# A change to a kernel

A Trainium2 kernel in raw Bass. Each change is traced through the code before it is run; then its result is given, and at the end why.

## The inputs

From the reference program:

~~~python
D_MODEL = 1024
BATCH = 1
SEQ = 1024
DEPTH = 2
CTX_LEN = 256
GRID_W = 64
N_MIXERS = 2
N_HEADS = 16
N_KV_HEADS = 4
HEAD_DIM = D_MODEL // N_HEADS
GROUP = N_HEADS // N_KV_HEADS
Q_WIDTH = N_HEADS * HEAD_DIM
KV_WIDTH = N_KV_HEADS * HEAD_DIM
WINDOW = 128
Q_BLOCK = 128
ROPE_BASE = 10000.0
AXIS_ROT = HEAD_DIM // 2
F_GROUPS = 4
N_EXPERTS = 64
TOP_K = 8
N_EXPERT_GROUPS = 8
TOPK_GROUPS = 4
EXPERT_FF = D_MODEL // 4
SHARED_FF = D_MODEL // 4
ROUTED_SCALE = 2.5
MOE_BLOCK = 128
N_ATTN_LAYERS = (DEPTH + N_MIXERS - 1) // N_MIXERS
N_FNET_LAYERS = DEPTH // N_MIXERS
DEEPNORM_ALPHA = (2.0 * DEPTH) ** 0.25
DEEPNORM_BETA = (8.0 * DEPTH) ** -0.25
LN_EPS = 1e-5
MOD_EPS = 1e-6
kernel_name = "hybrid_swa_fnet_moe_diffusion_trunk"
_drawn_inputs = setup_inputs
def setup_inputs(seed: int = 0) -> dict:
    key = jax.random.key(seed)
    ks = jax.random.split(key, 20)
    f32 = jnp.float32
    D = D_MODEL
    def nrm(k, shape, s):
        return jax.random.normal(k, shape, f32) * s
    qkv_col_scale = jnp.concatenate([jnp.ones((Q_WIDTH + KV_WIDTH,), f32),
                                     jnp.full((KV_WIDTH,), DEEPNORM_BETA, f32)])
    return {
        "x": nrm(ks[0], (BATCH, SEQ, D), 1.0),
        "c": nrm(ks[1], (BATCH, D), 1.0),
        "ctx": nrm(ks[2], (BATCH, CTX_LEN, D), 1.0),
        "c_ctx": nrm(ks[3], (D,), 1.0),
        "w_ada": nrm(ks[4], (DEPTH, D, 6 * D), D ** -0.5),
        "b_ada": nrm(ks[5], (DEPTH, 6 * D), 0.02),
        "ln_g": 1.0 + nrm(ks[6], (DEPTH, 2, D), 0.02),
        "ln_b": nrm(ks[7], (DEPTH, 2, D), 0.02),
        "attn_w_qkv": nrm(ks[8], (N_ATTN_LAYERS, D, Q_WIDTH + 2 * KV_WIDTH), D ** -0.5) * qkv_col_scale,
        "attn_w_o": nrm(ks[9], (N_ATTN_LAYERS, Q_WIDTH, D), Q_WIDTH ** -0.5 * DEEPNORM_BETA),
        "attn_sinks": nrm(ks[10], (N_ATTN_LAYERS, N_HEADS), 0.5),
        "fnet_w": nrm(ks[11], (N_FNET_LAYERS, D, D), D ** -0.5 * DEEPNORM_BETA),
        "router_w": nrm(ks[12], (DEPTH, D, N_EXPERTS), D ** -0.5),
        "router_bias": nrm(ks[13], (DEPTH, N_EXPERTS), 0.01),
        "exp_w_gate": nrm(ks[14], (DEPTH, N_EXPERTS, D, EXPERT_FF), D ** -0.5),
        "exp_w_up": nrm(ks[15], (DEPTH, N_EXPERTS, D, EXPERT_FF), D ** -0.5),
        "exp_w_down": nrm(ks[16], (DEPTH, N_EXPERTS, EXPERT_FF, D), EXPERT_FF ** -0.5 * DEEPNORM_BETA),
        "sh_w_gate": nrm(ks[17], (DEPTH, D, SHARED_FF), D ** -0.5),
        "sh_w_up": nrm(ks[18], (DEPTH, D, SHARED_FF), D ** -0.5),
        "sh_w_down": nrm(ks[19], (DEPTH, SHARED_FF, D), SHARED_FF ** -0.5 * DEEPNORM_BETA),
    }
def setup_inputs(seed=0):
    import zlib
    import numpy as np
    out = dict(_drawn_inputs(seed))
    spreads = {}
    factors = {'attn_sinks': 8.0}
    for name, (base, spread) in spreads.items():
        noise = np.random.default_rng([zlib.crc32(name.encode()), seed]).standard_normal(out[name].shape)
        drawn = base * np.exp(spread * noise) if base else spread * noise
        out[name] = __import__('jax').numpy.asarray(drawn.astype(out[name].dtype))
    for name, factor in factors.items():
        out[name] = (out[name] * factor).astype(out[name].dtype)
    return out
~~~

## The kernel

This version passes the check below. Parts that the changes do not touch are left out, as marked.

~~~python
from contextlib import ExitStack
import numpy as np
import concourse.bass as bass
from concourse import mybir
F32 = mybir.dt.float32
BF16 = mybir.dt.bfloat16
I32 = mybir.dt.int32
U32 = mybir.dt.uint32
ALU = mybir.AluOpType
ACT = mybir.ActivationFunctionType
AX = mybir.AxisListType.X
ds = bass.ds
P = 128
D = 1024
SEQ = 1024
CTX = 256
KT = D // P
NT = SEQ // P
CT = CTX // P
HEADS, KV_HEADS, HD = 16, 4, 64
# ... lines 21 to 27 left out
DEPTH = 2
ALPHA = (2.0 * DEPTH) ** 0.25
LN_EPS, MOD_EPS = 1e-5, 1e-6
FG = 4
FGW = D // FG
RING = 4
# ... lines 34 to 47 left out
YROWS = SEQ + P
DUMMY = SEQ
TABLE = 256
KSLOTS = NT + 2 + CT
CHUNK = 512
class Links:
    def __init__(self, eng, sem, base=0):
        self.eng, self.sem, self.base, self.n = eng, sem, base, 0
# ... lines 56 to 84 left out
    first, last = {}, {}
# ... lines 86 to 102 left out
def constants():
# ... lines 104 to 112 left out
    before = np.where(p[:, None] <= p[None, :], 0, gone)
    after = np.where(p[None, :] <= p[:, None], 0, gone)
    mask = np.stack([before, 0 * before, after], 1)
# ... lines 116 to 135 left out
        turns, _, last = schedule(l)
# ... lines 137 to 140 left out
    return {
# ... lines 142 to 152 left out
        "slots": np.tile((np.arange(9)[:, None] * P + p[None, :]).reshape(1, -1).astype(f), (P, 1)),
# ... lines 154 to 156 left out
def trunk(nc, A, out):
    dram = lambda name, shape, dt=F32: nc.dram_tensor(name, shape, dt).ap()
    q_dram = dram("qT_scratch", [NT, P, KT * P])
    u_dram = dram("u_scratch", [SEQ + P, D])
    y_dram = [dram(f"y_scratch{l}", [2 * YROWS, D]) for l in range(DEPTH)]
# ... lines 162 to 164 left out
    with ExitStack() as whole:
# ... lines 166 to 169 left out
            def sb(name, shape, dt=F32):
                return ctx.enter_context(nc.sbuf_tensor(name + tag, shape, dt))
            def ps(name, shape, dt=F32):
                return ctx.enter_context(nc.psum_tensor(name + tag, shape, dt))
            def sem(name):
                made.append(nc.alloc_semaphore(name + tag))
                return made[-1]
# ... lines 177 to 183 left out
        sb, _, sem = pools(whole)
# ... lines 185 to 190 left out
        shift1, scale1, gate1, shift2, scale2, gate2 = (mod[:, i * D:(i + 1) * D] for i in range(6))
# ... lines 192 to 197 stand in the diff
                sp.dma_start(mod[:, 0:2 * D], acc_dram[:, 0]).then_inc(early_sum_in, 16)
# ... lines 199 to 204 stand in the diff
                        rstd=sb("rstd", [P, 1]), asked=sem("var_ready"), ready=sem("root_ready"))
# ... lines 206 to 233 left out
        def project_qkv(kT, v, modc, mask, sink):
# ... lines 235 to 238 left out
            HALF = WIDE // 2
            LATER = len(ROUNDS) * KT * 2
            with ExitStack() as ctx:
# ... lines 242 to 245 left out
                uT = sb("uT", [P, KT, P])
# ... lines 247 to 252 left out
                spare = sb("ada_w", [P, 3, HALF])
# ... lines 254 to 262 left out
                stage = qk[:, 0:2 * CHUNK].rearrange("p (v c) -> p v c", v=2)
                psT = ps("psT", [P, KT, P])
# ... lines 265 to 279 left out
                own, mod_own, rope_own = sem("ada_own"), sem("mod_own"), sem("rope_own")
                u_done, uT_mm, uT_done = sem("u_done"), sem("uT_mm"), sem("uT_done")
# ... lines 282 to 298 left out
                with nc.Block(no_gpsimd_drain=True) as block:
# ... lines 300 to 362 left out
                    def _(dve):
# ... lines 364 to 392 left out
                        def rotate(s, t):
# ... lines 394 to 402 left out
                            src = qk[:].rearrange("p (h x b c) -> p h x b c", x=2, b=2, c=HD // 4)
# ... lines 404 to 434 left out
                        for s in range(N + 2):
# ... lines 436 to 445 left out
                            if 0 <= s - 2 < N:
                                dve.wait_ge(T_done, s - 1)
                                slot = s - 2 + NT + 2 if s - 2 < CT else s - 2 - CT + 1
# ... lines 449 to 460 left out
                    def _(act):
# ... lines 462 to 472 left out
                        for s in range(N + 2):
                            if 0 <= s - 1 < N:
                                is_ctx = s - 1 < CT
                                act.wait_ge(mm_done, s)
                                slot = s - 1 + NT + 2 if is_ctx else s - 1 - CT + 1
# ... lines 478 to 496 left out
                    def _(pe):
# ... lines 498 to 528 left out
                        for s in range(N + 2):
                            if 0 <= s - 1 < N:
# ... lines 531 to 539 left out
                                for c in (2,) if is_ctx else (2, 0, 1):
                                    if c == 0 and s - 1 > CT:
                                        pe.wait_ge(qk_done, s - 1 - CT)
                                    for k in range(KT):
                                        cols = w_kv[:, k] if c == 2 else w_q[:, k, c * 512:(c + 1) * 512]
# ... lines 545 to 568 left out
        def attend(kT, v, w_o, oT, first_q, mask, sink):
# ... lines 570 to 574 left out
            with ExitStack() as ctx:
# ... lines 576 to 588 left out
                set_up, own = sem("att_set_up"), sem("att_own")
                q_in = [sem(f"q_in{i}") for i in range(2)]
                w_in, zeroed, zero_out = sem("w_o_in"), sem("zero_rows_done"), sem("zero_rows_out")
# ... lines 592 to 605 left out
                def slot(t, j):
# ... lines 607 to 611 left out
                with nc.Block(no_gpsimd_drain=True) as block:
                    @block.sync
                    def _(sp):
                        def load(t):
                            sp.dma_start(qT[:, t % 2].rearrange("p k c -> p (k c)"), q_dram[t]).then_inc(q_in[t % 2], 16)
# ... lines 617 to 815 left out
        def mix(layer, src, w, logits, place, moving, ids, skey, slots, small,
                hot, pad, idx, xg, own_sems, first_mm, yo_out, load_in, load_down, expert):
            with ExitStack() as ctx:
                sb, ps, sem = pools(ctx)
                E, DEEP = EXPERTS, 4
# ... lines 821 to 823 left out
                lnp = sb("lnp1", [P, 2, D])
                u = sb("u2", [P, 2, D])
                uT = sb("u2T", [P, DEEP, KT, P])
# ... lines 827 to 847 left out
                yo = [mod[:, 0:D], old(D)]
# ... lines 849 to 861 left out
                psT = ps("mixT", [P, KT, P])
                psY = ps("mixY", [P, 2, 512])
                psG = ps("mixG", [P, 2, FF])
                psR = ps("mixR", [P, 512])
                psD = ps("mixD", [P, 2, 512])
# ... lines 867 to 869 left out
                own, hown, rown = sem("mix_own"), sem("sh_own"), sem("route_own")
                y_mm, u_done, wd_done = sem("y_mm"), sem("u2_done"), sem("sh_down_gated")
                uT_mm, uT_done, l_mm, l_done = (sem(n) for n in ("u2T_mm", "u2T_done", "l_mm", "l_done"))
                ut_done = sem("u2_blocks_done")
                g_mm, e_done, h_done = (sem(n) for n in ("g_mm", "sh_e_done", "sh_h_done"))
                hT_mm, hT_done, d_mm, yo_done = (sem(n) for n in ("hT_mm", "hT_done", "d_mm", "yo_done"))
# ... lines 876 to 881 left out
                with nc.Block(no_gpsimd_drain=True) as block:
# ... lines 883 to 1111 left out
                    def _(pe):
# ... lines 1113 to 1200 left out
                        for t in range(NT):
                            for _, rr, p, n in pieces(turns[0]):
                                last = pe.matmul(psG[p:p + n, 0, 0:3], hot[:, 0, t, p:p + n], moving[:, t, rr, 0:3],
                                                 start=t == 0, stop=t == NT - 1)
# ... lines 1205 to 1216 stand in the diff
                idx_all = sb("idx_all", [P, TABLE])
                w_all = sb("w_all", [P, TABLE])
# ... lines 1219 to 1233 left out
                psD = ps("exD", [P, 2, 512])
# ... lines 1235 to 1239 left out
                H_mm, hT_done, d_mm, y_done, out_idx = (sem(n) for n in ("H_mm", "ex_hT_done", "ex_d_mm", "ex_y_done", "out_idx"))
                h_own, all_added = sem("ex_h_own"), sem("all_added")
# ... lines 1242 to 1263 left out
                with nc.Block(no_gpsimd_drain=True) as block:
                    @block.sync
                    def _(sp):
# ... lines 1267 to 1272 left out
                        for s in range(RING, E):
# ... lines 1274 to 1276 left out
                            sp.wait_ge(d_mm, last_turn[s - RING] + 2)
                            load_down(sp, ex, s % RING)
                            if s == 40:
                                sp.wait_ge(yo_out[0], 16 * (NT // 2))
# ... lines 1281 to 1287 left out
                        with sp.Fori(0, blocks(sp)) as i:
                            ex, free = row(sp, i, 2, E - 1), row(sp, i, 3, 1023)
                            sp.wait_ge(d_mm, free)
# ... lines 1291 to 1300 stand in the diff
                        pool.iota(ks[:], [[P, 8]], base=0, channel_multiplier=0,
# ... lines 1302 to 1311 left out
                        def add(b, par):
                            pool.wait_ge(y_done, b + 1)
                            pool.wait_ge(out_idx, b + 1)
                            at_least(pool, added, b * 16)
                            if not isinstance(b, int):
                                settle(pool, waited)
                            pool.indirect_dma_start(out=y_dram[layer], out_offset=bass.IndirectOffsetOnAxis(ap=idx_out[:, par:par + 1], axis=0),
                                                    in_=yo[:, par], in_offset=None, compute_op=ALU.add).then_inc(added, 16)
                        for b in range(1, AHEAD):
                            gather(b, b % 2, 2)
                        for par in range(2):
                            pool.wait_ge(yo_out[par], 16 * (NT // 2))
                        gather(AHEAD, AHEAD % 2, 2)
                        for b in range(1, T):
# ... lines 1326 to 1337 stand in the diff
                            after(dve, idx_mm, b, 2)
                            for _, r, start, at, n in turns[b]:
                                last = dve.tensor_tensor(hot[:, par, :, at:at + n], place[:, :, r:r + 1].to_broadcast([P, NT, n]),
                                                         slots[:, start:start + n].unsqueeze(1).to_broadcast([P, NT, n]), ALU.is_equal)
                            last.then_inc(hot_done, 1)
                        def onehot_over(b, g, lag):
                            r, start = row(dve, g, 0, E - 1), row(dve, g, 1, SEQ)
                            after(dve, idx_mm, b, lag)
                            dve.tensor_tensor(hot[:, GP], place[:, :, ds(r, 1)].to_broadcast([P, NT, P]),
                                              slots[:, ds(start, P)].unsqueeze(1).to_broadcast([P, NT, P]),
                                              ALU.is_equal).then_inc(hot_done, 1)
# ... lines 1349 to 1380 left out
                        def hidden_over(b, i):
# ... lines 1382 to 1388 left out
                            dve.tensor_tensor(hid[:, GP].rearrange("t (k p) -> t p k", k=FK),
                                              e[:].rearrange("t (p k) -> t p k", k=FK),
                                              psG[1 - GP][:, 1].rearrange("t (p k) -> t p k", k=FK), ALU.mult).then_inc(h_done, 1)
                        def weigh_over(b, i):
                            dve.wait_ge(left_mm, i + 1)
                            dve.wait_ge(added, b * 16)
# ... lines 1395 to 1401 stand in the diff
                            dve.wait_ge(d_mm, b + 2)
                            at_least(dve, added, before)
                            dve.scalar_tensor_tensor(out=yo[:, par], in0=psD[:].rearrange("p a b -> p (a b)"), scalar=w_all[:, ds(b, 1)], in1=gate2,
                                                     op0=ALU.mult, op1=ALU.mult).then_inc(y_done, 1)
                        def targets(b, par, before):
                            at_least(dve, added, before)
                            j = 8 + (turns[b][1][3] // UNIT if isinstance(b, int) and len(turns[b]) > 1 else 0)
                            dve.scalar_tensor_tensor(out=idx_out[:, par:par + 1], in0=idx_all[:, ds(b, 1)], scalar=2.0, in1=small[:, j:j + 1],
                                                     op0=ALU.mult, op1=ALU.add).then_inc(out_idx, 1)
# ... lines 1411 to 1455 left out
                        for b in range(1, T):
# ... lines 1457 to 1471 left out
                            targets(b - 1, 1 - par, max(0, b - 2) * 16)
                            weigh(b - 1, 1 - par, max(0, b - 2) * 16)
                        targets(T - 1, 1 - GP, (T - 2) * 16)
                        weigh(T - 1, 1 - GP, (T - 2) * 16)
                        with dve.Fori(0, blocks(dve)) as i:
# ... lines 1477 to 1483 stand in the diff
                    def _(act):
# ... lines 1485 to 1493 left out
                        def rows(b, par, lag):
                            rows_read(act, b)
                            after(act, g_mm, b, lag)
                            act.activation(xT[:, par, KT // 2:], psX[:, KT // 2:], ACT.Copy).then_inc(xT_a, 1)
# ... lines 1498 to 1525 left out
                    def _(pe):
# ... lines 1527 to 1628 left out
                        turn_hidden(T - 1, 1 - GP)
                        down(T - 1)
                        with pe.Fori(0, blocks(pe)) as i:
                            gate_up_over(T + i, i)
                            index_over(T + 1 + i, i + 1)
# ... lines 1634 to 1644 stand in the diff
                pairs = sb("pairs", [P, P // 2])
                sm, nmean, ss, rstd = (sb(n, [P, NT]) for n in ("z_sum", "z_nmean", "z_ss", "z_rstd"))
                gain, offset = mod[:, 0:D], mod[:, D:2 * D]
# ... lines 1648 to 1663 stand in the diff
                                load(t + SLOTS + 2)
                            sp.wait_ge(x_done, t + 1)
                            sp.dma_start(out[0, t * P:(t + 1) * P, :], xo[:, t % 2]).then_inc(x_out[t % 2], 16)
                        for par in range(2):
                            sp.wait_ge(x_out[par], 16 * (NT // 2))
# ... lines 1669 to 1706 left out
                    def _(act):
                        for t in range(NT):
# ... lines 1709 to 1711 left out
                            act.activation(dead[:, t % 2], zt, ACT.Copy, accum_out=sm[:, at]).then_inc(sum_own, 1)
                            act.wait_ge(sum_own, t + 1)
                            act.activation(nmean[:, at], sm[:, at], ACT.Copy, scale=-1.0 / D).then_inc(mean_done, 1)
# ... lines 1715 to 1717 left out
                    def _(pe):
                        pe.wait_ge(paired, 1)
                        for t in range(NT):
# ... lines 1721 to 1732 stand in the diff
            WIDE = QUAD * CHUNK
            B = P // QUAD
            E1 = 2 * P + 1
            with ExitStack() as ctx:
                sb, ps, sem = pools(ctx)
                F = sb("f_feat", [P, NT, D])
# ... lines 1739 to 1756 stand in the diff
                banks = ps("f_banks", [P, 8, 512])
                psY, psF = banks[:, 0:2], banks[:, 4:6]
                psC = banks[:, 4].rearrange("p (c q) -> p c q", q=P)
# ... lines 1760 to 1767 stand in the diff
                folded, T_mm, uT_done, feat_mm, F_done = (sem(n) for n in ("folded", "T_mm", "uT_done", "feat_mm", "F_done"))
                ny_mm, ny_done, ny_out, B_mm, A_mm, Bs_done, upper, used = (sem(n) for n in (
                    "ny_mm", "ny_done", "ny_out", "B_mm", "A_mm", "Bs_done", "upper_done", "sums_used"))
                w_in, wx_in = sem("w_fnet_in"), sem("w_fnet_rows_in")
                with nc.Block(no_gpsimd_drain=True) as block:
                    @block.sync
                    def _(sp):
# ... lines 1775 to 1792 stand in the diff
                        sums(2)
                        load(3)
                        for buf, name in ((even_c, "even_c"), (odd_c, "odd_c"), (even_s, "even_s"), (odd_s, "odd_s")):
                            sp.dma_start(buf[:].rearrange("p a b -> p (a b)"), A[name]).then_inc(t_in, 16)
                        for i in range(4, NT):
                            load(i)
                        sp.wait_ge(feat_mm, 2 * NT)
                        sp.dma_start(w_f[:, 0:KT:2], A["fnet_w"][0].rearrange("(g a p) n -> p g a n", a=2, p=P)[:, :, 0]).then_inc(w_in, 16)
                        sp.wait_ge(ny_done, 4)
                        for g in range(FG):
                            sp.wait_ge(upper, g + 1)
                            sp.dma_start(fT[0:1, 2 * g + 1], ny[g:g + 1]).then_inc(ny_out, 16)
                        sp.wait_ge(ny_out, 16 * FG)
                        sp.wait_ge(w_in, 16)
                    @block.gpsimd
                    def _(pool):
# ... lines 1809 to 1825 left out
                        for g in range(FG):
                            pool.indirect_dma_start(out=w_f[:, 2 * g + 1], out_offset=None, in_=A["fnet_w"][0],
                                                    in_offset=bass.IndirectOffsetOnAxis(ap=wrow[:, g:g + 1], axis=0)).then_inc(wx_in, 16)
                        pool.wait_ge(wx_in, 16 * FG)
                    @block.vector
                    def _(dve):
# ... lines 1832 to 1838 stand in the diff
                            dve.wait_ge(u_made, 2 * j + 2)
                            at_least(dve, T_mm, k - 1)
                            tt(pm[:, m], u[:, 2 * j % 3], u[:, (2 * j + 1) % 3], ALU.subtract if m else ALU.add).then_inc(folded, 1)
                        for i, t in enumerate(TURN):
                            link = Links(dve, own, i * 4)
                            after(dve, x_done, i, 1)
                            dve.wait_ge(y_mm, i + 1)
# ... lines 1846 to 1851 left out
                            link(stt(out=z, in0=z, scalar=r["mv"][:, 0:1], in1=lnp[:, 0], op0=ALU.subtract, op1=ALU.mult))
                            if i >= 2:
                                fold(i - 2)
                            dve.wait_ge(r["ready"], i + 1)
                            stt(out=xs, in0=z, scalar=r["rstd"][:], in1=lnp[:, 1], op0=ALU.mult, op1=ALU.add).then_inc(x_done, 1)
                            assert link.n == 4
                        dve.wait_ge(x_done, NT)
                        link = Links(dve, last_own)
# ... lines 1860 to 1865 stand in the diff
                            Ae, Ao = banks[:, 3 * s, 0:E1], banks[:, 3 * s + 1, 0:FGW]
                            Be, Bo = Bs[:, s, 0], Bs[:, s, 1, 0:FGW]
                            dve.wait_ge(Bs_done, g + 1)
                            dve.wait_ge(A_mm, g + 1)
                            for b, near, far in ((1, pos, neg), (0, neg, pos)):
                                to = fT[:, 2 * g + b]
                                stt(out=to[:, 0:512:2], in0=Be[:, 0:FGW], scalar=near, in1=Ae[:, 0:FGW], op0=ALU.mult, op1=ALU.add)
# ... lines 1873 to 1877 left out
                    def _(act):
# ... lines 1879 to 1903 left out
                        def mean(i):
# ... lines 1905 to 1908 left out
                            act.activation(us, xs, ACT.Copy, accum_out=sm[:, at]).then_inc(u_own, 1)
                            act.wait_ge(u_own, 3 * i + 1)
                            act.activation(nmean[:, at], sm[:, at], ACT.Copy, scale=-1.0 / D).then_inc(u_own, 1)
                            act.wait_ge(u_own, 3 * i + 2)
                            act.activation(us, xs, ACT.Square, bias=nmean[:, at], accum_out=ss[:, at]).then_inc(u_asked, 1)
                        def normal(i):
                            at = slice(i, i + 1)
                            act.wait_ge(u_ready, i + 1)
                            act.activation(nb[:, at], nmean[:, at], ACT.Copy, scale=rstd[:, at]).then_inc(u_own, 1)
                            act.wait_ge(u_own, 3 * i + 3)
                            act.activation(u[:, i % 3], x[:, TURN[i]], ACT.Identity, scale=rstd[:, at], bias=nb[:, at]).then_inc(u_made, 1)
# ... lines 1920 to 1926 stand in the diff
                                act.activation(F[:, k, c * 512:(c + 1) * 512], psF[:, c], ACT.Copy).then_inc(F_done, 1)
# ... lines 1928 to 1951 left out
                        act.activation(ny[:, 0:512:2], ne[:, 0:FGW], ACT.Copy).then_inc(ny_done, 1)
                        act.activation(ny[:, 1:512:2], no, ACT.Copy).then_inc(ny_done, 1)
                        act.activation(ny[:, 512:SEQ:2], ne[:, FGW:0:-1], ACT.Copy).then_inc(ny_done, 1)
                        act.activation(ny[:, 513:SEQ:2], no[:, ::-1], ACT.Copy).then_inc(ny_done, 1)
                        for g in range(FG):
                            act.wait_ge(B_mm, g + 1)
                            at_least(act, used, g - 1)
                            act.activation(Bs[:, g % 2, :, 0:FGW], banks[:, 3 * (g % 2) + 2].rearrange("p (a k) -> p a k", a=2), ACT.Copy).then_inc(Bs_done, 1)
                        act.wait_ge(m_in, 32)
                    @block.tensor
                    def _(pe):
                        def total(i):
# ... lines 1964 to 1974 stand in the diff
                                last = pe.transpose(psC[:, c], first[:, c * P:(c + 1) * P], ident[:])
# ... lines 1976 to 1989 left out
                        def turn(k):
                            pe.wait_ge(folded, k + 1)
                            at_least(pe, uT_done, k)
                            for b in range(KT):
                                last = pe.transpose(psT[:, b], pm[:, k % 2, b * P:(b + 1) * P], ident[:])
                            last.then_inc(T_mm, 1)
                        def features(k):
                            if k == 0:
                                pe.wait_ge(col_done, 2)
                            pe.wait_ge(uT_done, k + 1)
                            for c in range(2):
# ... lines 2001 to 2007 stand in the diff
                        total(0)
# ... lines 2009 to 2034 left out
                        for g in range(FG):
                            s, at = 3 * (g % 2), g * FGW
                            at_least(pe, used, g - 1)
                            for m, table in enumerate((even_s, odd_s)):
                                for j in range(HALF):
                                    last = pe.matmul(banks[:, s + 2, m * FGW:(m + 1) * FGW], F[:, 2 * j + m, at + P:at + FGW], table[:, j],
                                                     start=j == 0, stop=j == HALF - 1)
                            last.then_inc(B_mm, 1)
                            for j in range(HALF):
                                pe.matmul(banks[:, s, 0:E1], F[:, 2 * j, at:at + P], even_c[:, j], start=j == 0, stop=False)
                            for b in range(2):
                                pe.matmul(banks[:, s, 0:1], feat[:, b, 0:P], shiftL[:, 2 * g + b:2 * g + b + 1], start=False, stop=b == 1)
# ... lines 2047 to 2053 stand in the diff
                moving = sb("moving", [P, NT, EXPERTS, 6], BF16)
                ids = sb("ids", [P, EXPERTS], I32)
                skey = sb("sorted_keys", [P, EXPERTS])
                slots = sb("slots", [P, 9 * P])
                small = sb("e_small", [P, 16])
                hot = mod[:, 2 * D:3 * D].bitcast(BF16).rearrange("p (a t c) -> p a t c", a=2, t=NT)
                pad, idx = sb("pad", [P, 2]), sb("idx", [P, 2], U32)
                own_sems = dict(hot_done=sem("hot_done"), idx_own=sem("idx_own"), idx_done=sem("idx_done"))
                first_mm, yo_out = sem("first_idx_mm"), [sem(f"yo_out{i}") for i in range(2)]
                w_in = [sem(f"w_in{i}") for i in range(RING)]
                wd_in = [sem(f"wd_in{i}") for i in range(RING)]
                gate = A["exp_w_gate"][layer].rearrange("e (p k) n -> e p (k n)", k=KT)
                up = A["exp_w_up"][layer].rearrange("e (p k) n -> e p (k n)", k=KT)
                down = A["exp_w_down"][layer].rearrange("e (p k) n -> e p (k n)", k=FK)
                def load_in(sp, ex, r):
                    for j, src in enumerate((gate, up)):
                        sp.dma_start(ring[r][:, j], src[ds(ex, 1)].rearrange("a p n -> (a p) n")).then_inc(w_in[r], 16)
                def load_down(sp, ex, r):
                    sp.dma_start(ring[r][:, 2], down[ds(ex, 1)].rearrange("a p n -> (a p) n")).then_inc(wd_in[r], 16)
                def expert(sp, r):
                    return sp.value_load(ids[0:1, r:r + 1], min_val=0, max_val=EXPERTS - 1)
                src_flat, w_flat = src[:].rearrange("p k s -> p (k s)"), w[:].rearrange("p k d -> p (k d)")
                SLOT = 3 * KT * FF
                xg = src_flat[:, SLOT:].rearrange("p (a d) -> p a d", a=2)
                yo = w_flat[:, SLOT:].rearrange("p (a d) -> p a d", a=2)
                ring = [src_flat[:, 0:SLOT].rearrange("p (j n) -> p j n", j=3), w_flat[:, 0:SLOT].rearrange("p (j n) -> p j n", j=3)]
                mix(layer, src, w[:], logits, place, moving, ids, skey, slots, small,
                    hot, pad, idx, xg, own_sems, first_mm, yo_out, load_in, load_down, expert)
# ... lines 2082 to 2093 stand in the diff
            v = sb("v", [P, KSLOTS, KVW])
# ... lines 2095 to 2109 stand in the diff
    import concourse.bacc as _bacc
    from concourse.bass_utils import run_bass_kernel_spmd as _run
# ... lines 2112 to 2121 left out
~~~

## The check

Each version is built for the chip and then run in the instruction-level simulator with its race detector on. The run must end, and the outputs must be finite and agree with the reference within bounds. A version can fail by a data race, a semaphore race, a deadlock, NaN or inf, wrong values, a read of memory that it has not written, or a refusal by the build. The simulator fills memory that was never written with NaN and refuses most reads of bytes that still belong to an earlier tile. The race detector takes semaphore waits and drains, with what follows from them, as order. Queue order serves between TensorE's matmuls and transposes, except in the row-tile case below; on another engine it does not order a compute instruction's write after an earlier compute instruction's read, whatever the distance. It also counts as data races, when nothing orders them, two engines on one PSUM bank and 32-partition quadrant, reads included; two matmuls from different row tiles of one tiling mode into one bank and quadrant; and two Pool instructions in which different Q7 cores both read or both write the same 16 partitions, the cores being counted from each operand's start partition. A wait on an engine's compute instruction covers its earlier compute instructions. Most reads of SBUF or PSUM bytes last written under another tensor's name are refused, padding included.

## Change 1, to the kernel above

~~~diff
--- before.py
+++ after.py
@@ -192,6 +192,8 @@
         gather_sems = [[sem(f"gathered_l{l}_{i}") for i in range(2)] for l in range(DEPTH)]
         scatter_sems = [sem(f"added_l{l}") for l in range(DEPTH)]
         early_sum_in, early_ln_in = sem("early_sum_in"), sem("early_ln_in")
+        summed_in = [[sem(f"y_in_l{l}_{i}") for i in range(3)] for l in range(DEPTH)]
+        norm_in = sem("norm_rows_in")
         q_out = sem("q_out")
         def fetch_early(sp, layer):
             if layer == 0:
@@ -199,6 +201,17 @@
             else:
                 for j, name in enumerate(("ln_g", "ln_b")):
                     sp.dma_start(mod[:, j * D:(j + 1) * D], A[name][layer, 1:2].to_broadcast([P, D])).then_inc(early_ln_in, 16)
+        def load_sums(sp, layer, t, buf, slot):
+            sp.dma_start(buf, y_dram[layer][2 * t * P:2 * (t + 1) * P].rearrange("(i q) d -> q i d", q=P)
+                         ).then_inc(summed_in[layer][slot], 16)
+        def add_sums(pe, out, pairs, sums, held, t):
+            picks, last = held[:, 1, t * P:(t + 1) * P], None
+            for c in range(2):
+                cols = slice(c * 512, (c + 1) * 512)
+                pe.matmul(out[:, c], picks, held[:, 0, cols], start=True, stop=False)
+                for h in range(2):
+                    last = pe.matmul(out[h * P // 2:(h + 1) * P // 2, c], pairs[:], sums[:, h, cols], start=False, stop=True)
+            return last
         def root(ctx, sem):
             sb, _, _ = pools(ctx)
             return dict(st=sb("bn", [P, 2, 6]), mv=sb("mean_var", [P, 2]), var=sb("var", [P, 1]),
@@ -1205,12 +1218,13 @@
                         last.then_inc(first_mm, 1)
                         down(7)
         def experts(layer, place, moving, ids, skey, ring, slots, small, w_in, wd_in, load_in, load_down, expert, spent,
-                    hot, pad, idx, xg, yo, own_sems, yo_out):
+                    hot, pad, idx, xg, yo, own_sems, yo_out, early_sums, early_tiles, early_norm):
             gathered, added = gather_sems[layer], scatter_sems[layer]
             E = EXPERTS
             turns, first, last_turn = schedule(layer)
             T = len(turns)
             GP, GB = T % 2, T // 2
+            assert GP == 1
             with ExitStack() as ctx:
                 sb, ps, sem = pools(ctx)
                 pick = sb("pick", [P, 6])
@@ -1291,10 +1305,16 @@
                             settle(sp, waited)
                             load_in(sp, ex, E % RING)
                             load_down(sp, ex, E % RING)
+                        sp.wait_ge(d_mm, last_turn[E - RING + 1] + 2)
                         n = blocks(sp)
+                        if layer == 0:
+                            for j, name in enumerate(("ln_g", "ln_b")):
+                                sp.dma_start(early_norm[:, j], A[name][layer, 1:2].to_broadcast([P, D])).then_inc(norm_in, 16)
+                        sp.wait_ge(added, (n + T - 1) * 16)
+                        sp.sem_inc(all_added, 1)
+                        for i, t in enumerate(early_tiles):
+                            load_sums(sp, layer, t, early_sums[i], i)
                         sp.wait_ge(gathered[GP], (GB + 1 + n) * 16)
-                        sp.sem_inc(all_added, 1)
-                        sp.wait_ge(added, (n + T) * 16)
                         sp.sem_inc(all_added, 1)
                     @block.gpsimd
                     def _(pool):
@@ -1326,12 +1346,11 @@
                             if b + AHEAD <= T:
                                 gather(b + AHEAD, (b + AHEAD) % 2, 2)
                             add(b - 1, (b - 1) % 2)
-                        add(T - 1, 1 - GP)
                         pool.wait_ge(table_in, 16)
                         n = blocks(pool)
                         with pool.Fori(0, n) as i:
+                            add(T - 1 + i, 1 - GP)
                             gather(T + 1 + i, GP, 1)
-                            add(T + i, GP)
                     @block.vector
                     def _(dve):
                         def onehot(b, par):
@@ -1395,7 +1414,7 @@
                             for c in range(2):
                                 if c == 1:
                                     dve.wait_ge(d_mm, b + 2)
-                                last = dve.scalar_tensor_tensor(out=yo[:, GP, c * 512:(c + 1) * 512], in0=psD[:, c], scalar=w_all[:, ds(b, 1)],
+                                last = dve.scalar_tensor_tensor(out=yo[:, 1 - GP, c * 512:(c + 1) * 512], in0=psD[:, c], scalar=w_all[:, ds(b, 1)],
                                                                 in1=gate2[:, c * 512:(c + 1) * 512], op0=ALU.mult, op1=ALU.mult)
                             last.then_inc(y_done, 1)
                         def weigh(b, par, before):
@@ -1477,7 +1496,8 @@
                             onehot_over(T + 1 + i, i + 1, 1)
                             hidden_over(T + i, i)
                             indices(T + 1 + i, GP, 1)
-                            targets(T + i, GP, (T + i) * 16)
+                            targets(T + i, 1 - GP, (T + i) * 16)
+                            dve.tensor_scalar(yo[:, GP], slots[:, 0:SEQ], idx_all[:, ds(T + i, 1)], None, ALU.is_equal)
                             weigh_over(T + i, i)
                             rows(T + 1 + i, GP, 1)
                     @block.scalar
@@ -1634,11 +1654,10 @@
                             turn_hidden(T + i, GP)
                             down_over(T + i, i)
                             turn_rows(T + 1 + i, GP, (GB + 2 + i) * 16)
-        def finish(layer):
+        def finish(layer, y, held):
             SLOTS, Z = 3, 3
             with ExitStack() as ctx:
                 sb, ps, sem = pools(ctx)
-                y = sb("y_in", [P, SLOTS, 2, D])
                 z = sb("fz", [P, Z, D])
                 dead = sb("f_dead", [P, 2, D])
                 xo = sb("fx", [P, 2, D])
@@ -1648,16 +1667,15 @@
                 psY = [ps(f"sumY{i}", [P, 2, 512]) for i in range(2)]
                 paired, y_mm, z_done, z_mid, x_done = (sem(n) for n in ("paired", "y_summed", "z_done", "z_mid", "x_done"))
                 sum_own, mean_done, sq_done, p_own, ready = (sem(n) for n in ("z_sum_own", "z_mean_done", "z_sq_done", "z_p_own", "z_ready"))
-                y_in, x_out = [sem(f"y_in{i}") for i in range(SLOTS)], [sem(f"x_out{i}") for i in range(2)]
+                y_in, x_out = summed_in[layer], [sem(f"x_out{i}") for i in range(2)]
                 with nc.Block(no_gpsimd_drain=True) as block:
                     @block.sync
                     def _(sp):
                         def load(t):
                             if t >= SLOTS:
                                 sp.wait_ge(y_mm, t - SLOTS + 1)
-                            sp.dma_start(y[:, t % SLOTS], y_dram[layer][2 * t * P:2 * (t + 1) * P].rearrange("(i q) d -> q i d", q=P)
-                                         ).then_inc(y_in[t % SLOTS], 16)
-                        for t in range(SLOTS + 2):
+                            load_sums(sp, layer, t, y[t % SLOTS], t % SLOTS)
+                        for t in range(SLOTS, SLOTS + 2):
                             load(t)
                         for t in range(NT):
                             if t + SLOTS + 2 < NT:
@@ -1721,12 +1739,8 @@
                             pe.wait_ge(y_in[t % SLOTS], 16 * (t // SLOTS + 1))
                             if t >= 2:
                                 pe.wait_ge(z_done, t - 1)
-                            for c in range(2):
-                                for i in range(2):
-                                    last = pe.matmul(psY[t % 2][i * P // 2:(i + 1) * P // 2, c], pairs[:],
-                                                     y[:, t % SLOTS, i, c * 512:(c + 1) * 512], start=True, stop=True)
-                            last.then_inc(y_mm, 1)
-        def fourier(layer, fT, w_f):
+                            add_sums(pe, psY[t % 2], pairs, y[t % SLOTS], held, t).then_inc(y_mm, 1)
+        def fourier(layer, fT, w_f, y, held, lnp):
             HALF = NT // 2
             TURN = [t for j in range(HALF) for t in (j, j + HALF)]
             QUAD = 4
@@ -1739,18 +1753,17 @@
                 even_c, odd_c, even_s, odd_s = (sb(n, [P, HALF, E1 if n == "even_c" else FGW]) for n in ("even_c", "odd_c", "even_s", "odd_s"))
                 feat, featS = sb("feat", [P, FGW // P, FGW]), sb("feat_scaled", [P, KT, FGW])
                 Bs = sb("f_bs", [P, 2, 2, E1])
-                ny = sb("f_ny", [FG, SEQ])
+                spare = sb("f_ny", [P, SEQ])
+                ny = spare[0:FG]
                 consts = sb("f_consts", [P, 24])
                 wrow = sb("f_wrow", [P, FG], I32)
                 shiftL, scaleT = sb("f_shift", [P, KT]), sb("f_scale", [P, KT])
                 pairs = sb("pairs", [P, P // 2])
                 sm, nmean, ss, rstd, nb = (sb(n, [P, NT]) for n in ("u_sum", "u_nmean", "u_ss", "u_rstd", "u_shift"))
                 r = root(ctx, sem)
-                lnp, z = fT[:, 1:3], fT[:, 3]
-                y = [fT[:, 4:6], fT[:, 6:8], F[:, 6:8]]
-                u, pm = w_f[:, 0:3], w_f[:, 3:5]
-                uT = w_f[:, 5:7].rearrange("p a (k c) -> p a k c", k=KT)
-                stage = w_f[:, 7].rearrange("p (a c) -> p a c", a=2)
+                z, u, pm = fT[:, 3], fT[:, 4:7], F[:, 6:8]
+                uT = [a.rearrange("p (k c) -> p k c", k=KT) for a in (fT[:, 7], spare[:])]
+                stage = Bs[:].rearrange("p a b k -> p (a b k)")[:, 0:D].rearrange("p (a c) -> p a c", a=2)
                 first = F[:, 0, 0:CHUNK]
                 bias_a, bias_b = fT[:, 0], F[:, 1:6].rearrange("p t d -> p (t d)")
                 bias = lambda at, n: bias_a[0:1, at:at + n] if at < D else bias_b[0:1, at - D:at - D + n]
@@ -1760,8 +1773,8 @@
                 psT = banks[:, 2:4].rearrange("p a (k c) -> p (a k) c", c=P)
                 rowacc = [banks[:, 6], banks[:, 7], banks[:, 6]]
                 flat = lambda a: a.rearrange("p a b -> p (a b)")
-                paired, y_mm, ln_in, own, x_done = (sem(n) for n in ("paired", "y_summed", "ln_in", "fin_own", "x_done"))
-                y_in = [sem(f"y_in{i}") for i in range(3)]
+                paired, y_mm, own, x_done = (sem(n) for n in ("paired", "y_summed", "fin_own", "x_done"))
+                y_in, ln_in = summed_in[layer], norm_in
                 acc_in, b_in, c_in, t_in = [early_sum_in, sem("acc_in1"), sem("acc_in2")], sem("ada_b_in"), sem("f_consts_in"), sem("f_tables_in")
                 col_mm, col_done, row_mm, staged, m_out, m_in = (sem(n) for n in ("col_mm", "col_done", "row_mm", "row_staged", "row_out", "row_in"))
                 u_own, u_asked, p_own, u_ready, u_made, last_own = (sem(n) for n in ("u_own", "u_asked", "u_p_own", "u_ready", "u_made", "u_last_own"))
@@ -1775,18 +1788,12 @@
                         def load(i):
                             if i >= 3:
                                 sp.wait_ge(y_mm, i - 2)
-                            t = TURN[i]
-                            sp.dma_start(y[i % 3], y_dram[layer][2 * t * P:2 * (t + 1) * P].rearrange("(i q) d -> q i d", q=P)
-                                         ).then_inc(y_in[i % 3], 16)
+                            load_sums(sp, layer, TURN[i], y[i % 3], i % 3)
                         def sums(q):
                             sp.dma_start(mod[:, q * WIDE:(q + 1) * WIDE], acc_dram[:, q]).then_inc(acc_in[q], 16)
-                        load(0)
-                        for j, name in enumerate(("ln_g", "ln_b")):
-                            sp.dma_start(lnp[:, j], A[name][layer, 1:2].to_broadcast([P, D])).then_inc(ln_in, 16)
-                        load(1)
+                        load(2)
                         sp.dma_start(bias_a[0:1], A["b_ada"][layer + 1:layer + 2, 0:D]).then_inc(b_in, 16)
                         sp.dma_start(bias_b[0:1], A["b_ada"][layer + 1:layer + 2, D:]).then_inc(b_in, 16)
-                        load(2)
                         for buf, name in ((feat[:].rearrange("p a b -> p (a b)"), "feat"), (consts[:], "f_consts"), (wrow[:], "f_wrow")):
                             sp.dma_start(buf, A[name]).then_inc(c_in, 16)
                         sums(1)
@@ -1832,7 +1839,6 @@
                         tt, stt = dve.tensor_tensor, dve.scalar_tensor_tensor
                         halved = ident[:].rearrange("p (r j) -> p r j", j=2)
                         tt(pairs[:], halved[:, :, 0], halved[:, :, 1], ALU.add).then_inc(paired, 1)
-                        dve.memset(Bs[:, :, 0, FGW:E1], 0.0)
                         dve.wait_ge(ln_in, 32)
                         def fold(k):
                             j, m = divmod(k, 2)
@@ -1860,6 +1866,8 @@
                         normalise(dve, link, r, x[:, TURN[-1]], u[:, (NT - 1) % 3], MOD_EPS, NT + 1).then_inc(u_made, 1)
                         fold(NT - 2)
                         fold(NT - 1)
+                        dve.wait_ge(m_out, 32)
+                        dve.memset(Bs[:, :, 0, FGW:E1], 0.0)
                         neg, pos = consts[:, 0:1], consts[:, 1:2]
                         for g in range(FG):
                             s = g % 2
@@ -1920,7 +1928,7 @@
                         def turned(k):
                             act.wait_ge(T_mm, k + 1)
                             at_least(act, feat_mm, 2 * (k - 1))
-                            act.activation(uT[:, k % 2], psT, ACT.Copy).then_inc(uT_done, 1)
+                            act.activation(uT[k % 2], psT, ACT.Copy).then_inc(uT_done, 1)
                         def features(k):
                             for c in range(2):
                                 act.wait_ge(feat_mm, 2 * k + c + 1)
@@ -1964,11 +1972,7 @@
                             pe.wait_ge(y_in[i % 3], 16 * (i // 3 + 1))
                             if i >= 1:
                                 pe.wait_ge(own, 4 * (i - 1) + 1)
-                            for c in range(2):
-                                for h in range(2):
-                                    last = pe.matmul(psY[h * P // 2:(h + 1) * P // 2, c], pairs[:],
-                                                     y[i % 3][:, h, c * 512:(c + 1) * 512], start=True, stop=True)
-                            last.then_inc(y_mm, 1)
+                            add_sums(pe, psY, pairs, y[i % 3], held, TURN[i]).then_inc(y_mm, 1)
                         def columns():
                             pe.wait_ge(staged, 1)
                             for c in range(QUAD):
@@ -2001,7 +2005,7 @@
                                 at_least(pe, F_done, 2 * (k - 1) + c + 1)
                                 for g in (2 * c, 2 * c + 1):
                                     for b in range(2):
-                                        last = pe.matmul(psF[:, c, g % 2 * FGW:(g % 2 + 1) * FGW], uT[:, k % 2, 2 * g + b], featS[:, 2 * g + b],
+                                        last = pe.matmul(psF[:, c, g % 2 * FGW:(g % 2 + 1) * FGW], uT[k % 2][:, 2 * g + b], featS[:, 2 * g + b],
                                                          start=b == 0, stop=b == 1)
                                 last.then_inc(feat_mm, 1)
                         pe.wait_ge(paired, 1)
@@ -2047,7 +2051,7 @@
                             for j in range(HALF):
                                 last = pe.matmul(banks[:, s + 1, 0:FGW], F[:, 2 * j + 1, at:at + P], odd_c[:, j], start=j == 0, stop=j == HALF - 1)
                             last.then_inc(A_mm, 1)
-        def moe(layer, src, w, logits, right):
+        def moe(layer, src, w, logits, early_sums, early_tiles, early_norm=None):
             with ExitStack() as ctx:
                 sb, _, sem = pools(ctx)
                 place = sb("place", [P, NT, EXPERTS])
@@ -2082,12 +2086,10 @@
                 more = sb("ring", [P, RING - 2, 3, KT * FF])
                 ring += [more[:, i] for i in range(RING - 2)]
                 experts(layer, place, moving, ids, skey, ring, slots, small, w_in, wd_in, load_in, load_down, expert, logits[:],
-                        hot, pad, idx, xg, yo, own_sems, yo_out)
-                right.close()
+                        hot, pad, idx, xg, yo, own_sems, yo_out, early_sums, early_tiles, early_norm)
         logits = whole.enter_context(nc.sbuf_tensor("logits", [P, NT, EXPERTS], F32))
         def beside(ctx, name, shape):
             return ctx.enter_context(nc.sbuf_tensor(name, shape, F32, side="right"))
-        right = ExitStack()
         with ExitStack() as ctx:
             sb, _, _ = pools(ctx)
             kT = sb("kT", [P, KV_HEADS, KSLOTS * P])
@@ -2095,15 +2097,15 @@
             first_q = sb("first_q", [P, 2 * D])
             mask, sink = sb("mask", [P, 3, P], BF16), sb("sink", [P, HEADS])
             project_qkv(kT, v, first_q, mask, sink)
-            w_o = beside(right, "w_o", [P, KT, D])
-            oT = beside(right, "oT", [P, KT, SEQ])
-            attend(kT, v, w_o, oT, first_q, mask, sink)
-        moe(0, oT, w_o, logits, right)
-        right = ExitStack()
-        w_f, fT = beside(right, "w_fnet", [P, KT, D]), beside(right, "fT", [P, KT, SEQ])
-        fourier(0, fT, w_f)
-        moe(1, fT, w_f, logits, right)
-        finish(1)
+            wide_w = beside(whole, "wide_w", [P, KT, D])
+            wide_t = beside(whole, "wide_t", [P, KT, SEQ])
+            attend(kT, v, wide_w, wide_t, first_q, mask, sink)
+        held = wide_w[:, 6:8]
+        sums = [wide_w[:, 2 * i:2 * i + 2] for i in range(3)]
+        moe(0, wide_t, wide_w, logits, sums[0:2], (0, NT // 2), sums[2])
+        fourier(0, wide_t, wide_w, sums[0:2] + [wide_t[:, 1:3]], held, sums[2])
+        moe(1, wide_t, wide_w, logits, sums, range(3))
+        finish(1, sums, held)
 _INS = ["x", "c", "ctx", "c_ctx", "w_ada", "b_ada", "ln_g", "ln_b", "attn_w_qkv", "attn_w_o", "attn_sinks", "fnet_w",
         "router_w", "router_bias", "exp_w_gate", "exp_w_up", "exp_w_down", "sh_w_gate", "sh_w_up", "sh_w_down"]
 def kernel(**inputs):
~~~

### Trace

**1. Hunks in order.**
- New top-level semaphores `summed_in` (3 per layer) and `norm_in`; helpers `load_sums` and `add_sums`.
- `experts`: new arguments, `assert GP == 1`; SP tail waits `d_mm`, loads norm rows and early sums, expects `(n + T - 1) * 16` on `added`.
- Pool: `add(T - 1)` moves into the loop, so the last block is never scattered.
- DVE: `weigh_over` and `targets` use parity `1 - GP`; a one-hot goes to `yo[:, GP]`.
- `finish`: buffers come from outside; sums through `add_sums`.
- `fourier`: `lnp`, `y`, `held` passed in; `u`, `pm`, `uT`, `stage` moved; the `Bs` memset moved late behind `m_out`; two loads and the norm loads removed.
- Tail: `wide_w` and `wide_t` live in `whole`.

**2. Is `held` really the last block?** `SLOT = 3*8*256 = 6144`, so `yo` is `w_flat[:, 6144:8192]`, which is `wide_w[:, 6:8]`, the same bytes and the same tensor name as `held`. With `GP == 1`, `held[:, 0]` is `yo[:, 1 - GP]` (weighted rows) and `held[:, 1]` is the one-hot of `idx_all[:, ds(T + i, 1)]` against `slots[:, 0:SEQ]`, whose column s holds s. A dummy index of 1024 or more matches nothing. In `add_sums`, `picks` is [128 rows, 128 tokens] and gives each token its row. The arithmetic holds if n is at least 1; the draw has 8192 assignments over 64 experts of mean 128, but `schedule` and the lines that set n are left out.

**3. Do the scatter counts close?** Adds before the loop are 0..T-2. Iteration 0 adds T-1, iteration n-1 adds T+n-2, giving T+n-1 adds, which equals SP's `(n + T - 1) * 16`. DVE at i=0 waits `added >= T*16`, met by Pool's iteration 0, whose `y_done >= T` comes from `weigh(T - 1, ...)`. At a middle i, Pool needs `y_done >= T+i` from DVE iteration i-1, while the gather it issues next needs indices that DVE issues before its `targets` wait. No cycle appears.

**4. Is the new write of `yo[:, GP]` ordered?** The last scatter reading that half is block T-2; `targets` has just waited `added >= (T+i)*16`, which covers it. Between trips, `y_done` after the one-hot, then Pool's add, then `added`, orders write after write. The scalar column is the same one that `targets` reads one instruction earlier; its producer's wait lies in left-out lines. Operands are fp32 SBUF at partition 0: legal.

**5. Do the early loads hit live weights?** `ring[1]` is `wide_w[:, 0:6]`, exactly `sums[0..2]`. Its last expert is s=61, and `E - RING + 1 = 61`; the wait `last_turn[61] + 2` has the form already used to free a slot. Loop loads go to `E % RING = 0`, which lies in `wide_t`. The y loads follow all adds. Layer 0 loads tiles 0 and 4, equal to `TURN[0]` and `TURN[1]`, and `fourier` resumes with `load(2)`; layer 1 loads 0, 1, 2 and `finish` resumes at 3. Semaphores count 16 per visit in both. No printed line waits on `all_added`, whose two increments changed meaning.

**6. PSUM accumulation.** The full 128-partition matmul with `start=True` clears and sets bits in the bank; the two 64-partition ones with `start=False` add to it. All have 128 contraction rows, so no two row tiles meet. The flags rule on the Trainium skill's "PSUM — Partial Sum Buffer" page is kept.

**7. Moved buffers in `fourier`.** `pm = F[:, 6:8]`: `F[:, 6]` is written by ACT for k=6, after `T_mm >= 7`, when `pm[0]` has had its last transpose; `F[:, 7]` likewise for k=7. `u`, `z` and `uT[0]` in `fT` are overwritten by the final DVE instructions only after `A_mm`, which follows every fold and feature matmul. `spare` becomes `ny` after the features. Even rows of `w_f`, overlaying sums, `lnp` and `held`, load after `feat_mm >= 16`, behind all totals and folds. Pool's wait for the odd rows is left out.

**8. `stage` inside `Bs`.** The first 1024 of 1028 elements alias it. DVE waits `m_out >= 32` before its memset of flat columns 256 and 770. ACT also writes `Bs` for g=0 and 1, and `at_least(act, used, g - 1)` gives nothing there. Whether ACT itself waited on `m_out` earlier, perhaps before the `m_in` loads it awaits, lies in left-out lines; no verdict from that.

**9. Does the moved memset reach its readers?** Before the change it stood ahead of the folds, so `folded`, then PE, then `A_mm` carried its completion back to DVE. Now it reads:
`dve.wait_ge(m_out, 32)`, `dve.memset(Bs[:, :, 0, FGW:E1], 0.0)`, with no increment, after `fold(NT - 1)`.
For g=0 DVE next waits `Bs_done >= 1` and `A_mm >= 1`. `Bs_done` comes from ACT after `B_mm`, and `A_mm` from PE; neither depends on anything DVE issued after the last fold. So neither covers the memset. For g=1 the same is true: `used` is awaited only from g=2.

**10. Is column 256 read?** `Be = Bs[:, s, 0]` keeps all 257 columns while `Bo` is cut to `FGW`. The printed first instruction reads `Be[:, 0:FGW]`, without it. The mirrored half follows in left-out lines; the matching `ny` line uses `ne[:, FGW:0:-1]`, which includes 256, and zeroing the column serves only such a read. Hence DVE would read its own write with no semaphore between, for g=0 and g=1.

**11. Does queue order serve?** The Trainium skill's page "VectorE: DVE Perf Modes" says that the per-instruction flush does not make a same-engine read-after-write safe, and that a semaphore or one intervening instruction removed the staleness it measured. At least one instruction does intervene here, so the values would probably be right; but the check counts waits and drains as order, and neither is printed. A detector forgiving that distance would let it through.

**12. Weighing.** The held block, counts, early loads and aliases close on printed lines. The remaining fault is the unsignalled memset in `fourier`, met on every schedule if the detector demands a wait; behind it stands the unseen ACT ordering on `stage`. A data race on `Bs` is the forecast, with real doubt over whether same-engine distance is accepted.

Verdict before the run: it fails with a data race (chance of passing: 45 in 100).

### Result

The version failed with a data race.

~~~text
RaceCondition: Single-core race (core 0)
READ(f_bs_10) without proper synchronization with prior op WRITE(f_bs_10) which is DVE instruction #1983, but this READ is only synchronized with DVE instructions through #1982.
Prior Instruction I-16711 : DVE Memset wait:S[row_out_10]>=32 out=[dt.float32@f_bs_10_set+256:[[1028, 128], [514, 2]]] mode=Const constant=0 
Current Instruction I-16716 : DVE TensorScalarPtr out=[dt.float32@wide_t_set+1536:[[8192, 128], [2, 256]]] in=[dt.float32@f_bs_10_set+256:[[1028, 128], [-1, 256]], dt.float32@f_consts_10_set:[[24, 128], [1, 1]], dt.float32@f_banks_10_set+256:[[4096, 128], [-1, 256]]] op0=AluOpType.mult reverse0=False op1=AluOpType.add reverse1=False apply_transpose=False is_tensor_scalar_addr=False is_scalar_tensor_tensor=True is_tensor_tensor_scan=False negate_second_output=False 
~~~

## Trying a fix

Step 9 found this fault, with step 10's reader. I-16711, the prior WRITE and DVE #1983, is the moved memset; I-16716 is the mirrored READ of `f_bs_10` from +256, ordered only through #1982. The repair tried here signals the memset and makes DVE wait before the loop.

~~~diff
--- before.py
+++ after.py
@@ -1868,5 +1868,6 @@
                         fold(NT - 1)
                         dve.wait_ge(m_out, 32)
-                        dve.memset(Bs[:, :, 0, FGW:E1], 0.0)
+                        dve.memset(Bs[:, :, 0, FGW:E1], 0.0).then_inc(paired, 1)
+                        dve.wait_ge(paired, 2)
                         neg, pos = consts[:, 0:1], consts[:, 1:2]
                         for g in range(FG):
~~~

The memset's completion now raises `paired` to 2 and DVE waits for it, so the reads for g=0 and g=1 are both ordered. PE's wait for `paired` at 1 was passed long before, through `y_mm` and the folds, so the second increment is safe; no semaphore or space is added. The stopped READ already followed `Bs_done >= 1`, so ACT's first write over `stage` raised nothing. Layer 1's experts and `finish`, not known to have been reached, are the remaining risk. Chance of passing: 77 in 100.

The patched version passed the check.

The run confirms that signalling the memset and waiting for it suffices for the check, in the layers and `finish` that the forecast left open too; the patched version was not run on a chip. The patch cures the fault and keeps the whole change. Moving the memset and its `m_out` wait ahead of `fold(NT - 1)` could let `folded` carry the order instead, provided that nothing which raises `m_out` waits for that fold; those lines are left out, and this is untried.

## Why change 1 failed

The deciding rule is the check's: waits and drains, with what follows from them, are order, and an instruction standing between a write and its read on VectorE is not. Before the change the memset stood ahead of every fold, so each later `folded` carried its completion through PE back to DVE at `dve.wait_ge(A_mm, g + 1)`.

On a chip, the Vector page says that the flush does not make a same-engine read-after-write safe, but measured that one intervening DVE op removed the staleness. The near-half `scalar_tensor_tensor` intervenes, so wrong data is unlikely; this is measurement, not a guarantee, and not run here.

The trace in hindsight. Step 9 decided it, and the message bears it out for g=0; for g=1 the same argument was not run without the wait, and the patched version orders both.

Step 10 rested on left-out lines for the read of column 256; the message prints that read. Step 11's doubt, whether same-engine distance would be forgiven, is settled: an instruction intervenes and the detector still objects.

Step 8 left open whether ACT waits for `m_out` before writing `Bs`. The patched version adds nothing there and the check accepts it, so the order likely lies in left-out lines. Steps 2, 4, 5 and 7 also leaned on left-out code; the pass raises no objection there.

To carry over. When a write is moved on VectorE, look from its new place for an increment, on it or on a later compute instruction of that engine, that a wait ahead of its reader covers, directly or through another engine. If there is none, the check asks for such an increment and wait, or for a drain, even with another instruction between.
